# A change to a kernel

A Trainium2 kernel in raw Bass. Each change is traced through the code before it is run; then its result is given, and at the end why.

## The inputs

From the reference program:

~~~python
D_MODEL = 1024
BATCH = 1
SEQ = 512
DEPTH = 2
D_MIX = D_MODEL
LRU_WIDTH = D_MIX // 4
LRU_BLOCKS = 4
LRU_BLOCK_W = LRU_WIDTH // LRU_BLOCKS
CONV_WIDTH = 4
LRU_C = 8.0
MLA_HEADS = 6
MLA_NOPE = 64
MLA_ROPE = 32
MLA_V = 64
MLA_Q_RANK = 192
MLA_KV_RANK = 128
NSA_HEADS = 6
NSA_KV_HEADS = 2
NSA_GROUP = NSA_HEADS // NSA_KV_HEADS
NSA_HEAD_DIM = 64
NSA_KV = NSA_KV_HEADS * NSA_HEAD_DIM
CMP_LEN = 32
CMP_STRIDE = 16
CMP_HIDDEN = 128
SEL_LEN = 64
SEL_TOPK = 16
WINDOW = 512
FORCE_BONUS = 1.0e3
Q_BLOCK = 128
D_FF = 2816
N_EXPERTS = 8
TOP_K = 2
D_FF_EXPERT = 1408
N_DENSE = (DEPTH + 1) // 2
N_MOE = DEPTH // 2
ROPE_THETA = 10000.0
EPS = 1e-6
NEG_INF = -1.0e30
IN_SPLITS = (LRU_WIDTH, LRU_WIDTH,
             MLA_Q_RANK, MLA_KV_RANK, MLA_ROPE,
             NSA_HEADS * NSA_HEAD_DIM, NSA_KV, NSA_KV, NSA_KV, NSA_KV, NSA_KV, NSA_KV, 3 * NSA_HEADS)
IN_COLS = sum(IN_SPLITS)
kernel_name = 'hymba_style_lru_mla_nsa_moe_block'
~~~

The reference program's inputs, by name, type and shape:

~~~text
x: float32 [1, 512, 1024]
norm_mix: float32 [2, 1024]
w_in: float32 [2, 1024, 2034]
lru_conv_w: float32 [2, 4, 256]
lru_conv_b: float32 [2, 256]
lru_wa: float32 [2, 4, 64, 64]
lru_ba: float32 [2, 256]
lru_wx: float32 [2, 4, 64, 64]
lru_bx: float32 [2, 256]
lru_lambda: float32 [2, 256]
mla_q_norm: float32 [2, 192]
mla_w_uq: float32 [2, 192, 576]
mla_kv_norm: float32 [2, 128]
mla_w_ukv: float32 [2, 128, 768]
nsa_cmp_pos: float32 [2, 2, 32, 64]
nsa_cmp_w1: float32 [2, 2, 2048, 128]
nsa_cmp_w2: float32 [2, 2, 128, 64]
nsa_gate_b: float32 [2, 18]
w_out: float32 [2, 1024, 1024]
norm_ffn: float32 [2, 1024]
ffn_w_gate: float32 [1, 1024, 2816]
ffn_w_up: float32 [1, 1024, 2816]
ffn_w_down: float32 [1, 2816, 1024]
router_w: float32 [1, 1024, 8]
moe_w_gate: float32 [1, 8, 1024, 1408]
moe_w_up: float32 [1, 8, 1024, 1408]
moe_w_down: float32 [1, 8, 1408, 1024]
norm_final: float32 [1024]
~~~

## The kernel

This version passes the check below. Parts that the changes do not touch are left out, as marked.

~~~python
from contextlib import ExitStack
import concourse.bass as bass
from concourse import mybir
ALU = mybir.AluOpType
ACT = mybir.ActivationFunctionType
F32 = mybir.dt.float32
BF16 = mybir.dt.bfloat16
F16 = mybir.dt.float16
I32 = mybir.dt.int32
AX_X = mybir.AxisListType.X
P = 128
T = 512
TT = T // P
DM = 1024
KC = DM // P
DEPTH = 2
# ... lines 17 to 21 left out
NOPE, ROPE, HD = 64, 32, 64
# ... lines 23 to 30 left out
FE = 1408
# ... lines 32 to 48 left out
NF = len(FEAT)
# ... lines 50 to 69 left out
NW = NF + KC
GELU_ROOT = 0.7978845608028654
TANH_DUO, FINISH_DUO = 12, 14
WS, WR = 2, 3
# ... lines 74 to 80 left out
NPP = _at
# ... lines 82 to 87 left out
ITEMS = 2 * TT
# ... lines 89 to 95 left out
def trunk(nc, io, known):
    with ExitStack() as ctx:
# ... lines 98 to 106 left out
        def signal(family, *item, by=1):
            raised[family] = raised.get(family, 0) + by
            raised_to[(family,) + item] = raised[family]
            return sem_of(family), by
        def ready(family, *item):
            return sem_of(family), known[(family,) + item] if known else 1
# ... lines 113 to 119 left out
        ident = sb("ident", P)
        identb = sb("identb", P // 2)[:, :].bitcast(BF16)
        identh = sb("identh", P // 2)[:, :].bitcast(F16)
        lower = sb("lower", P)
        rot64 = sb("rot64", P)
        rot32 = sb("rot32", ROPE)
        ones = sb("ones", P)
        causal = sb("causal", T)
# ... lines 128 to 132 left out
        eps = sb("eps", 1)
        trig = sb("trig", 4 * T)
        cos64, sin64, cos32, sin32 = (trig[:, i * T:(i + 1) * T] for i in range(4))
        pp = sb("pp", DEPTH * NPP)
# ... lines 137 to 148 left out
        wring_hi, wring_lo = (v[:, :].bitcast(F16).rearrange("p (s k m) -> p s k m", s=WR, k=KC)
# ... lines 150 to 211 left out
        sq = room(2 * T).rearrange("p (s t) -> p s t", s=2)
        rms, rstd = room(T), room(T)
        early, early_sq = tmp[:, 2, :], tmp[:, 3, :]
# ... lines 215 to 271 left out
        bank = [ctx.enter_context(nc.psum_tensor(f"bank{i}", [P, T], F32)) for i in range(8)]
        RING = 8
# ... lines 274 to 276 left out
        ring_of = {}
        last_reader = {}
        dense_sems = ("gate_mm", "up_mm", "silu", "product", "act_ready", "down_mm", "y_added", "hi_ready", "lo_ready",
# ... lines 280 to 283 left out
        moe_sems = ("hi_ready", "lo_ready", "up_mm", "down_mm", "silu", "product", "act_ready", "y_out", "turned_mm",
# ... lines 285 to 293 left out
        def par(l, name, i=0, n=1):
            a = l * NPP + PC[name] + i
            return pp[:, a:a + n]
        def roped_tensor(name, c):
            return {"q": qn[:, c, :], "kc": kcT, "ks": ksT, "kw": kwT, "kpe": kpe[NOPE:DQK, :]}[name]
        def feat_index(name, c):
            return [(f[0], f[1]) for f in FEAT].index((name, c))
        still = identb.unsqueeze(1).broadcast_to([P, TT, P])
        def spare(pe, n, b, w, x):
# ... lines 303 to 311 stand in the diff
                for f in range(FC):
                    slot = f % GS
                    pe.wait_ge(D["lo_ready"], e * FC + f + 1)
                    pe.wait_ge(D["product"], e * FC + FC + last_in(2, f) + 1)
                    def gate_or_up(g, k):
                        return product(bank[2 * (f % 2) + g][:, :], gu_hi[:, slot, g, k, :], gu_lo[:, slot, g, k, :],
                                       hh[:, k, :], hl[:, k, :], k == 0, k == KC - 1)
                    if f == 0:
                        for k in range(KC):
                            pe.wait_ge(*ready("hl", 0, "ffn", k))
                            gate_mm = gate_or_up(0, k)
                            if k == KC - 1:
                                gate_mm.then_inc(D["gate_mm"], 1)
                            up_mm = gate_or_up(1, k)
                        up_mm.then_inc(D["up_mm"], 1)
                    else:
                        for k in range(KC):
                            gate_mm = gate_or_up(0, k)
                        gate_mm.then_inc(D["gate_mm"], 1)
                        for k in range(KC):
                            up_mm = gate_or_up(1, k)
                        up_mm.then_inc(D["up_mm"], 1)
                pe.wait_ge(D["wd_lo_ready"], e * FC + 2 * FC)
                pe.wait_ge(D["y_added"], e * KC + KC - 4 + 1)
                spare(pe, 8, bank[4], wd_hi[:, 0, 0:P], wd_hi[:, 0, 0:T])
                pe.wait_ge(D["act_ready"], e * FC + FC)
                for m in range(KC):
                    pe.wait_ge(D["y_added"], e * KC + KC + m - 4 + 1)
                    for f in range(FC):
                        mm = product(bank[4 + m % 4][:, :], wd_hi[:, f, m * P:(m + 1) * P],
                                     wd_lo[:, f, m * P:(m + 1) * P], act_hi[:, f, :], act_lo[:, f, :],
# ... lines 343 to 352 stand in the diff
                for i in range(TT):
                    t = slice(i * P, (i + 1) * P)
                    out = b[:, i * NE:(i + 1) * NE]
                    pe.matmul(out, hh[:, k, t], wrt_hi[:, k, :], start=(k == 0 and i == 0), stop=False,
                              skip_group_check=True)
                    pe.matmul(out, hh[:, k, t], wrt_lo[:, k, :], start=False, stop=False, skip_group_check=True)
                    mm = pe.matmul(out, hl[:, k, t], wrt_hi[:, k, :], start=False, stop=(k == KC - 1),
                                   skip_group_check=True)
                if k == KC - 1:
                    mm.then_inc(*signal("router_mm"))
                for i in range(TT):
                    ring_of[("tok_h", i)] = 4 + i
                    mm = pe.transpose(bank[4 + i][:, :].bitcast(BF16)[:, k * P:(k + 1) * P],
                                      hh[:, k, i * P:(i + 1) * P], identb)
                    if k == KC - 1:
                        mm.then_inc(*signal("tok_h_mm", i))
                if k < KC - 1:
                    spare(pe, 3, beside, identb, still)
            def turn_half(src, family, unit, dtype):
                for i in range(TT):
                    b = take((family, i), (family, i), 4)[:, :].bitcast(dtype)
                    for k in range(KC):
                        mm = pe.transpose(b[:, k * P:(k + 1) * P], src[:, k, i * P:(i + 1) * P], unit)
                    mm.then_inc(*signal(family + "_mm", i))
            b = take(("count",), ("places",), 4)
            spare(pe, 9, b, identb, still)
            pe.wait_ge(*ready("sel"))
            pe.wait_ge(*ready("counters"))
            for j in range(TT):
                mm = pe.matmul(b[:, TT * NE:(TT + 1) * NE], onesb, selb[:, j, :], start=(j == 0), stop=(j == TT - 1))
            for i in range(TT):
                for j in range(i + 1):
                    mm = pe.matmul(b[:, i * NE:(i + 1) * NE], lowerb if j == i else onesb, selb[:, j, :],
                                   start=(j == 0), stop=(j == i))
            mm.then_inc(*signal("count_mm"))
            turn_half(hl, "tok_l", identh, F16)
# ... lines 389 to 422 left out
        def experts_pe(pe, product):
# ... lines 424 to 476 left out
            def up_stream(G):
# ... lines 478 to 481 left out
                pe.wait_ge(M["product"], FC + G - 1)
# ... lines 483 to 531 left out
            with pe.If(over > 0):
                pe.wait_ge(M["gathered"], NE * KC)
                pe.wait_ge(M["product"], FC + NG)
                pe.wait_ge(M["turned"], TURNED[NE])
                pe.wait_ge(M["turned_last"], 1)
                with pe.Fori(1, ROUNDS) as r:
                    with pe.Fori(0, NE) as e:
# ... lines 539 to 549 left out
                        for f in range(FC):
                            pe.wait_ge(M["lo_ready"], n * FC + FC + f + 1)
                            pe.wait_ge(M["product"], n * FC + FC + last_in(2, f) + 1)
# ... lines 553 to 557 left out
                        pe.wait_ge(M["product"], n * FC + 2 * FC)
# ... lines 559 to 570 left out
        def experts_act(act):
# ... lines 572 to 579 left out
            def result(j, cap):
                out, src = results_part(j, cap)
                act.activation(out, src, ACT.Copy, scale=1.0 / (SW * SX)).then_inc(M["y_out"], 1)
            def turned(j, b, cap, by):
                out, src = turned_part(j, b, cap)
                act.copy(out, src).then_inc(M["turned"], by)
# ... lines 586 to 602 left out
            for G in range(NG):
                n, f = divmod(G, FC)
                act.wait_ge(M["up_mm"], G + 1)
                if G >= 2:
                    act.wait_ge(M["product"], FC + G - 1)
# ... lines 608 to 646 left out
            with act.If(over > 0):
                act.wait_ge(M["down_mm"], FC + NG)
                act.wait_ge(M["stored_last"], STORED[NE] - STORED[NE - 1])
                with act.Fori(1, ROUNDS) as r:
                    with act.Fori(0, NE) as e:
# ... lines 652 to 661 left out
                        for f in range(FC):
                            act.wait_ge(M["up_mm"], n * FC + f + 1)
                            act.wait_ge(M["product"], n * FC + FC + last_in(2, f) + 1)
# ... lines 665 to 679 left out
        def experts_dve(dve, places):
# ... lines 681 to 697 left out
            def split_product(b, two, three, cap, n_product, n_split):
                dve.scalar_tensor_tensor(out=eaf[:, two, 0:cap], in0=b[:, cap:2 * cap], scalar=1.0 / SW,
                                         in1=esg[:, two, 0:cap], op0=ALU.mult, op1=ALU.mult).then_inc(M["product"], 1)
                dve.wait_ge(M["product"], n_product)
# ... lines 702 to 794 left out
        def _(pe):
            place = [0]
            def take(job, reader, banks=RING):
                at = place[0] % banks
                place[0] = at + 1
                if at in last_reader:
                    pe.wait_ge(*ready(*last_reader[at]))
                last_reader[at] = reader
                ring_of[job] = at
                return bank[at]
            def emptied(*banks):
                for at in banks:
                    pe.wait_ge(*ready(*last_reader[at]))
            def norm_sum(tag, chunks, rows):
                b = take(("ssq",) + tag, ("rms",) + tag)
                for k in range(chunks):
                    pe.wait_ge(*ready("sq", *tag, k))
# ... lines 812 to 823 stand in the diff
                return pe.matmul(out, w_lo, x_hi, start=False, stop=last)
            pe.sem_inc(D["up_mm"], FC)
            pe.sem_inc(D["down_mm"], KC)
            pe.sem_inc(M["down_mm"], FC)
            pe.wait_ge(*ready("first_consts"))
            for l in range(DEPTH):
                place[0] = 1
# ... lines 831 to 847 stand in the diff
                            name, c, rows, p0 = FEAT[j]
                            J = NW * l + j
                            mm = product(pair[j][p0:p0 + rows, :], wring_hi[:, J % WR, k, 0:rows],
                                         wring_lo[:, J % WR, k, 0:rows], hh[:, k, :], hl[:, k, :], k == 0, k == KC - 1)
                            if k == KC - 1:
                                mm.then_inc(*signal("w_used", J))
                def hidden_beside(step, which):
# ... lines 855 to 857 left out
                    b = take(("hid", l, s), ("hid", l, s))
# ... lines 859 to 866 left out
                def feat(j):
# ... lines 868 to 872 left out
                    b = take(("feat", l, j), ("feat", l, j))
                    J = NW * l + j
                    pe.wait_ge(*ready("w_lo", J))
                    hidden = hidden_beside("feat", j)
                    for k in range(KC):
                        for _ in zip(range(LP // KC), hidden):
                            pass
                        mm = product(b[p0:p0 + rows, :], wring_hi[:, J % WR, k, 0:rows],
                                     wring_lo[:, J % WR, k, 0:rows], hh[:, k, :], hl[:, k, :], k == 0, k == KC - 1)
                    mm.then_inc(*signal("w_used", J))
                def tok(i):
                    if i == 0:
                        pe.wait_ge(*ready("wtok_lo", l))
                    b = take(("tok", l, i), ("tok", l, i))
                    t = slice(i * P, (i + 1) * P)
                    hidden = hidden_beside("tok", i)
                    for k in range(KC):
                        for _ in zip(range(LP // KC), hidden):
                            pass
                        mm = product(b[:, 0:TOKW], hh[:, k, t], hl[:, k, t], wtok_hi[:, k, :], wtok_lo[:, k, :],
                                     k == 0, k == KC - 1)
                    mm.then_inc(*signal("tok_mm", l, i))
                def rope_turn(which):
                    name, c = which
                    src = roped_tensor(name, c)
# ... lines 898 to 900 left out
                    b = take(("rot", l, name, c), ("roped", l, name, c))
                    pe.wait_ge(*(ready("kpe_up", l) if name == "kpe" else ready("feat", l, feat_index(name, c))))
                    if name == "kpe":
                        mm = pe.matmul(b[NOPE:DQK, :], rot32[NOPE:DQK, :], src, start=True, stop=True)
                    else:
                        mm = pe.matmul(b[:, :], rot64[:, :], src, start=True, stop=True)
# ... lines 907 to 909 left out
                def uq(h):
# ... lines 911 to 913 left out
                    b = take(("uq", l, h), ("qrope", l, h))
# ... lines 915 to 917 left out
                def uk(j):
                    if j == 0:
                        pe.wait_ge(*ready("latent", l, "kv", 0))
                    b = take(("uk", l, j), ("uk", l, 2 * j + 1))
# ... lines 922 to 999 left out
                def turn(g):
                    u, i = divmod(g, TT)
                    if 0 < g < TT:
                        spare(pe, 2, out_bank[0], identb, still)
                    for ab in range(2):
# ... lines 1005 to 1010 left out
                        for kb in range(i + 1):
                            at = kb if ab == 0 else i - kb
                            mm = pe.transpose(turn_bank[n % 2][:, at * P:(at + 1) * P],
                                              Pt[u % 2][:, ab, OFF[i] + kb * P:OFF[i] + (kb + 1) * P],
                                              ident[:, :])
                        mm.then_inc(*signal("pt_mm", l, n))
                def values(u, kb):
# ... lines 1018 to 1020 left out
                    if opens and kb == 0:
# ... lines 1022 to 1024 left out
                        if before is not None:
                            pe.wait_ge(*ready("mix", l, before))
# ... lines 1027 to 1055 left out
                for m in range(KC):
                    J = NW * l + NF + m
                    b = take(("out", l, m), ("x_mixed", l, m))
                    pe.wait_ge(*ready("w_lo", J))
                    if m == 0:
                        spare(pe, 7, b, wring_hi[:, J % WR, 0, :], wring_hi[:, J % WR, 0:4, :])
                        pe.wait_ge(*ready("mix", l, 4))
                        pe.wait_ge(*ready("lru_out", l, LC - 1))
                    for k in range(KC):
                        mm = product(b[:, :], wring_hi[:, J % WR, k, :], wring_lo[:, J % WR, k, :], mixh[:, k, :],
                                     mixl[:, k, :], k == 0, k == KC - 1)
# ... lines 1067 to 1075 stand in the diff
        def _(act):
            norms = []
            def squares(tag, parts):
                for k, (src, r, wait) in enumerate(parts):
                    if wait is not None:
                        act.wait_ge(*wait)
                    if k >= 2:
                        act.wait_ge(*ready("ssq", *tag, k - 2))
                    act.activation(sq[0:r, k % 2, :], src, ACT.Square).then_inc(*signal("sq", *tag, k))
            def root(tag, parts, width):
                act.wait_ge(*ready("ssq", *tag, parts - 1))
# ... lines 1087 to 1093 stand in the diff
                root(tag, len(parts), width)
            def halves(tag):
                for k in range(KC):
                    act.wait_ge(*ready("hf", *tag, k))
                    act.activation(hh[:, k, :], hf[:, k % 2, :], ACT.Copy,
                                   scale=SX).then_inc(*signal("hh", *tag, k))
            def w_hi(J):
                act.wait_ge(*ready(f"wstage{J % WS}", J))
                if J >= WR:
                    act.wait_ge(*ready("w_used", J - WR))
                act.activation(wring_hi[:, J % WR, :, :], wstage[:, J % WS, :, :], ACT.Copy,
# ... lines 1105 to 1113 left out
            def dense_half(e, ahead):
                for f in range(FC):
                    act.wait_ge(D["gate_mm"], e * FC + f + 1)
                    act.wait_ge(D["product"], e * FC + FC + last_in(2, f) + 1)
                    act.activation(sg[:, f % 2, :], bank[2 * (f % 2)][:, :], ACT.Silu,
                                   scale=1.0 / (SW * SX)).then_inc(D["silu"], 1)
                    if f + LEAD < FC:
                        gu_hi_part(e, f + LEAD)
# ... lines 1122 to 1128 stand in the diff
                if l > 0:
                    for J in range(NW * l, NW * l + WS):
                        w_hi(J)
                act.activation(rms[:, 0:1], eps[:, 0:1], ACT.Sqrt)
                if l == 0:
                    for k in range(KC):
# ... lines 1135 to 1138 left out
                        act.activation(first_sq(k), xT[:, k, :], ACT.Square).then_inc(*signal("sq", l, "mix", k))
                    for J in range(WS):
                        w_hi(J)
                else:
                    squares((l, "mix"), [(xT[:, KC - 1, :], P, x_ready(l, 0))])
                root((l, "mix"), 1, DM)
                halves((l, "mix"))
                for J in range(NW * l + WS, NW * l + WR):
# ... lines 1147 to 1150 left out
                def feat(j):
                    name, c, rows, p0 = FEAT[j]
                    act.wait_ge(*ready("w_used", NW * l + j))
                    b = bank[ring_of[("feat", l, j)]]
# ... lines 1155 to 1161 left out
                    if j < NF - 1:
                        w_hi(NW * l + j + WR)
# ... lines 1164 to 1169 left out
                def tok(i):
                    act.wait_ge(*ready("tok_mm", l, i))
                    act.activation(vtok[:, i, :], bank[ring_of[("tok", l, i)]][:, 0:TOKW], ACT.Copy,
                                   scale=1.0 / (SW * SX)).then_inc(*signal("tok", l, i))
                def latent_squares(which):
# ... lines 1175 to 1177 left out
                    else:
                        act.wait_ge(*ready("feat", l, feat_index("kvdn", 0)))
                        act.wait_ge(*ready("ssq", l, "q", 0))
# ... lines 1181 to 1183 left out
                def uq(h):
                    act.wait_ge(*ready("uq_mm", l, h))
                    act.activation(qh[0:DQK, h, :], bank[ring_of[("uq", l, h)]][0:DQK, :], ACT.Copy,
                                   scale=SCALE_MLA).then_inc(*signal("uq", l, h))
                def uk(j):
                    act.wait_ge(*ready("uk_mm", l, j))
                    b = bank[ring_of[("uk", l, j)]]
# ... lines 1191 to 1193 left out
                def uv(i):
# ... lines 1195 to 1197 left out
                    act.copy(vm[:, i, :], bank[ring_of[("uv", l, i)]][:, 0:HEADS * HD]).then_inc(*signal("uv", l, i))
                def compress_hidden(s):
# ... lines 1200 to 1202 left out
                    act.activation(hid, bank[ring_of[("hid", l, s)]][:, 0:2 * NCMP],
# ... lines 1204 to 1218 left out
                def lru_gates(c):
# ... lines 1220 to 1222 left out
                    act.activation(sq[:, c, :], bank[ring_of[("lru", l, c, 0)]][:, :], ACT.Sigmoid,
                                   bias=par(l, "ba", c)).then_inc(*signal("lru", l, c, 0))
                    act.wait_ge(*ready("lru_mm", l, c, 1))
                    act.activation([rms, rstd][c], bank[ring_of[("lru", l, c, 1)]][:, :], ACT.Sigmoid,
                                   bias=par(l, "bx", c)).then_inc(*signal("lru", l, c, 1))
# ... lines 1228 to 1238 left out
                def lru_root(_):
                    for c in range(LC):
                        act.wait_ge(*ready("lru_step", "square", l, c))
                        act.activation(tmp[:, 2 + c, :], tmp[:, 2 + c, :],
                                       ACT.Sqrt).then_inc(*signal("lru_root", l, c))
                def turn_cmp(_):
                    for h in range(HEADS):
                        act.wait_ge(*ready("pct_mm", l, h))
                        act.copy(PTc[0:NCMP, h, :],
                                 bank[ring_of[("pct", l, h)]][0:NCMP, :]).then_inc(*signal("pct", l, h))
# ... lines 1249 to 1256 left out
                def exps(g):
# ... lines 1258 to 1261 left out
                    for ab in range(2):
                        n, N, at = 2 * g + ab, (i + 1) * P, 2 * i + ab
                        act.wait_ge(*ready("nmx", l, n))
                        act.activation(Pt[u % 2][:, ab, OFF[i]:OFF[i] + N], score_bank[n % 4][:, 0:N], ACT.Exp,
                                       bias=nmx[:, n % 8:n % 8 + 1], scale=-1.0,
                                       accum_out=ssum[:, u % 2, at:at + 1]).then_inc(*signal("p", l, n))
# ... lines 1268 to 1277 left out
                for g in range(ND + 3):
                    if g < ND:
                        exps(g)
                    if g == 2:
                        w_hi(NW * l + NF - 1 + WR)
# ... lines 1283 to 1286 left out
                for m in range(WR, KC):
                    w_hi(NW * l + NF + m)
# ... lines 1289 to 1295 left out
                act.activation(rms[:, 0:1], eps[:, 0:1], ACT.Sqrt)
                norm_rms((l, "ffn"), [(xT[:, KC - 1, :], P, ready("x_mixed", l, KC - 1))], DM)
                halves((l, "ffn"))
# ... lines 1299 to 1308 left out
                else:
                    for family, tok_, dtype in (("tok_h", tok_h, BF16), ("tok_l", tok_l, F16)):
                        for i in range(TT):
                            act.wait_ge(*ready(family + "_mm", i))
                            act.copy(tok_[:, i, :], bank[ring_of[(family, i)]][:, :].bitcast(dtype)
                                     ).then_inc(*signal(family, i))
                    experts_act(act)
            act.activation(rms_row[:, 0:1], eps[:, 0:1], ACT.Sqrt)
            for i in range(TT):
# ... lines 1318 to 1321 left out
                act.activation(rms_row[:, i:i + 1], total[:, i:i + 1], ACT.Sqrt, bias=eps[:, 0:1],
# ... lines 1323 to 1328 left out
        def _(dve):
            chained = sem("dve_chained")
            chain = [0]
            def link(ins):
                chain[0] += 1
                ins.then_inc(chained, 1)
# ... lines 1335 to 1346 stand in the diff
                if name == "hf":
                    lower_half(tag, KC - 1)
            def lower_half(tag, k):
                dve.wait_ge(*ready("hh", *tag, k))
                dve.scalar_tensor_tensor(out=hl[:, k, :], in0=hf[:, k % 2, :], scalar=SX, in1=hh[:, k, :],
                                         op0=ALU.mult, op1=ALU.subtract).then_inc(*signal("hl", *tag, k))
            def w_remainder(J):
                dve.wait_ge(*ready("w_hi", J))
                dve.scalar_tensor_tensor(out=wring_lo[:, J % WR, :, :], in0=wstage[:, J % WS, :, :], scalar=SW,
                                         in1=wring_hi[:, J % WR, :, :], op0=ALU.mult,
                                         op1=ALU.subtract).then_inc(*signal("w_lo", J))
            def keep(chunk, src, label):
                link(dve.tensor_scalar(mixh[:, chunk, :], src, SX, None, ALU.mult))
                dve.scalar_tensor_tensor(out=mixl[:, chunk, :], in0=src, scalar=SX, in1=mixh[:, chunk, :],
                                         op0=ALU.mult, op1=ALU.subtract).then_inc(*signal(*label))
            def rope(dst, src, rotated, cos, sin, a, b, label):
                link(dve.tensor_tensor(a, src, cos, ALU.mult))
                link(dve.tensor_tensor(b, rotated, sin, ALU.mult))
                if dst.shape != a.shape:
                    a, b = (v.unsqueeze(1).broadcast_to(list(dst.shape)) for v in (a, b))
                dve.tensor_tensor(dst, a, b, ALU.add).then_inc(*signal(*label))
# ... lines 1368 to 1378 left out
            def dense_half(e, ahead):
                for f in range(FC):
# ... lines 1381 to 1384 left out
                    dve.scalar_tensor_tensor(out=af[:, f % 2, :], in0=bank[2 * (f % 2) + 1][:, :],
                                             scalar=1.0 / SW, in1=sg[:, f % 2, :], op0=ALU.mult,
                                             op1=ALU.mult).then_inc(D["product"], 1)
                    dve.wait_ge(D["product"], e * FC + FC + f + 1)
# ... lines 1389 to 1398 left out
                for m in range(KC):
                    if not ahead and m >= KC - WS:
                        w_remainder(NW + m - (KC - WS))
# ... lines 1402 to 1405 left out
            dve.sem_inc(D["product"], FC)
            dve.sem_inc(D["y_added"], KC)
            dve.sem_inc(D["wd_lo_ready"], FC)
            dve.sem_inc(M["product"], FC)
            dve.sem_inc(M["lo_ready"], FC)
            dve.wait_ge(*ready("first_consts"))
            for l in range(DEPTH):
                if l == 0:
                    for k in range(1, KC):
                        dve.wait_ge(*ready("sq", l, "mix", k))
                        if k >= 2:
                            dve.wait_ge(*ready("summed", k - 1))
                        dve.tensor_tensor(early, first_sq(0) if k == 1 else early, first_sq(k),
# ... lines 1419 to 1421 left out
                normed((l, "mix"), [(hf[:, k % 2, :], xT[:, k, :], par(l, "norm_mix", k), P) for k in range(KC)], "hf")
# ... lines 1423 to 1470 left out
                def rope_step(which):
                    name, c = which
                    src = roped_tensor(name, c)
# ... lines 1474 to 1538 left out
                def cmp_probs(_):
# ... lines 1540 to 1549 left out
                    dve.reciprocal(ginv, gates).then_inc(*signal("ginv", l))
# ... lines 1551 to 1588 left out
                def scale(g):
# ... lines 1590 to 1600 left out
                    dve.reciprocal(r, r).then_inc(*signal("scale", l, g))
                    dve.wait_ge(*ready("scale", l, g))
                def scaled(n):
                    u, at = divmod(n, ITEMS)
# ... lines 1605 to 1629 left out
                for m in range(KC):
                    dve.wait_ge(*ready("w_used", NW * l + NF + m))
# ... lines 1632 to 1655 left out
                else:
# ... lines 1657 to 1671 left out
                    dve.tensor_tensor(lg, lg, rmx.unsqueeze(2).broadcast_to([P, TT, NE]),
# ... lines 1673 to 1675 left out
                    b = bank[ring_of[("count",)]]
# ... lines 1677 to 1680 left out
                    link(dve.tensor_tensor(cmp3, rank.unsqueeze(1).broadcast_to(square),
                                           rank.unsqueeze(2).broadcast_to(square), ALU.is_gt))
                    link(dve.tensor_reduce(rank, cmp3, AX_X, ALU.add))
                    link(dve.tensor_tensor(perm, rank.unsqueeze(1).broadcast_to(square),
                                           index.unsqueeze(2).broadcast_to(square), ALU.is_equal))
                    link(dve.tensor_tensor(cmp3, perm, index.unsqueeze(1).broadcast_to(square), ALU.mult))
                    link(dve.tensor_reduce(load, cmp3, AX_X, ALU.add))
                    dve.tensor_copy(order[:, :], load).then_inc(*signal("order"))
                    def by_rank(out, of_expert):
                        link(dve.tensor_tensor(cmp1, of_expert.unsqueeze(2).broadcast_to(full),
                                               perm.unsqueeze(1).broadcast_to(full), ALU.mult))
# ... lines 1692 to 1697 left out
                    def places():
# ... lines 1699 to 1701 left out
                        link(dve.reciprocal(rsm, rsm))
                        link(dve.tensor_tensor(lg, gate, rsm.unsqueeze(2).broadcast_to([P, TT, NE]), ALU.mult))
# ... lines 1704 to 1712 left out
                        for which, at, out in ((key_first, 0, gate_first), (key_second, TT, gate_second)):
                            link(dve.tensor_tensor(pick, key, which.unsqueeze(2).broadcast_to([P, TT, NE]), ALU.is_equal))
                            link(dve.tensor_tensor(pick, pick, gate, ALU.mult))
                            link(dve.tensor_reduce(out, pick, AX_X, ALU.add))
                            dve.tensor_scalar(row_index[:, at:at + TT], which, -1.0, None,
                                              ALU.add).then_inc(*signal("rows"))
                        link(dve.tensor_tensor(cmp3, count.unsqueeze(1).broadcast_to(square), perm, ALU.mult))
# ... lines 1720 to 1730 left out
            for i in range(TT + 1):
# ... lines 1732 to 1736 left out
                if i >= 1:
# ... lines 1738 to 1740 left out
                    if i == 1:
                        dve.reciprocal(rstd_row[:, 0:1], rms_row[:, 0:1]).then_inc(*signal("row_rstd"))
                        continue
                    link(dve.reciprocal(rstd_row[:, i - 1:i], rms_row[:, i - 1:i]))
                    dve.wait_ge(*ready("second_added", i - 1))
                    dve.scalar_tensor_tensor(out=first_row[i - 1], in0=second_row[i - 1], scalar=rstd_row[:, i - 1:i],
                                             in1=gfin, op0=ALU.mult, op1=ALU.mult).then_inc(*signal("out", i - 1))
        @block.gpsimd
        def _(pool):
            pool.wait_ge(*ready("consts"))
            pool.tensor_copy(identb, ident[:, :]).then_inc(*signal("by_pool", "unit"))
            pool.tensor_copy(identh, ident[:, :]).then_inc(*signal("by_pool", "unit"))
            pool.memset(iota[:, :], 0.0).then_inc(*signal("by_pool", "zeros"))
            pool.wait_ge(*ready("by_pool", "zeros"))
            def early_squares(tag, wait):
                for k in range(KC - 1):
                    pool.wait_ge(*wait(k))
                    if k == 0:
                        pool.tensor_tensor(early, xT[:, k, :], xT[:, k, :], ALU.mult).then_inc(*signal("early", *tag, k))
                        continue
                    if k >= 2:
                        pool.wait_ge(*ready("early", *tag, k - 1))
                    pool.tensor_tensor(early_sq, xT[:, k, :], xT[:, k, :], ALU.mult).then_inc(*signal("early_sq", *tag, k))
                    pool.wait_ge(*ready("early_sq", *tag, k))
                    pool.wait_ge(*ready("early", *tag, k - 1))
                    pool.tensor_tensor(early, early, early_sq, ALU.add).then_inc(*signal("early", *tag, k))
            for l in range(DEPTH):
                if l > 0:
                    early_squares((l, "mix"), lambda k: (D["y_added"], KC * HALVES + k + 1))
                for s, src in enumerate((kcT, vcT)):
# ... lines 1771 to 1775 left out
                    for g in range(2):
                        rows = src[g * HD:(g + 1) * HD, :]
# ... lines 1778 to 1788 left out
                if l == 0:
                    pool.wait_ge(*ready("nmx", l, 0))
                    blank = results_dram.rearrange("(p a) d -> p (a d)", p=P).rearrange("p (a n) -> p a n", n=256)
                    for a in range(0, blank.shape[1], 16):
                        n = min(16, blank.shape[1] - a)
                        pool.dma_start(blank[:, a:a + n, :], iota[:, 0:256].unsqueeze(1).broadcast_to([P, n, 256])
                                       ).then_inc(*signal("blank", by=16))
                pool.wait_ge(*ready("lru_out", l, LC - 1))
                early_squares((l, "ffn"), lambda k: ready("x_mixed", l, k))
                if l == 1:
                    pool.wait_ge(*ready("late_consts"))
                    pool.tensor_copy(lowerb, lower[:, :]).then_inc(*signal("counters"))
                    pool.tensor_copy(onesb, ones[:, :]).then_inc(*signal("counters"))
# ... lines 1802 to 1814 left out
            pool.tensor_tensor(first_row[0], first_row[0], gfin, ALU.mult).then_inc(*signal("by_pool", "out"))
        @block.sync
        def _(sp):
            for k in range(0, KC, 2):
                sp.dma_start(xT[:, k:k + 2, :], io["x"][:, k * T:(k + 2) * T].rearrange("p (k t) -> p k t", k=2)
                             ).then_inc(*signal(f"x_loaded{k // 2}", by=16))
            def chunk(J):
                if J >= WS:
                    sp.wait_ge(*ready("w_lo", J - WS))
# ... lines 1824 to 1830 stand in the diff
            for l in range(DEPTH):
                if l > 0:
                    sp.wait_ge(*x_ready(l, 0))
                for J in range(NW * l + WS, NW * (l + 1)):
                    chunk(J)
                    j = J - NW * l
# ... lines 1837 to 1847 left out
                    if j == 8 and l == 1:
                        sp.wait_ge(*ready("blank"))
                        sp.dma_start(iota[:, :], io["iota"]).then_inc(*signal("late_consts", by=16))
                        for name, dst in (("lower", lower), ("tri", tri), ("byrank", byrank)):
                            sp.dma_start(dst[:, :], io[name]).then_inc(*signal("late_consts", by=16))
# ... lines 1853 to 1864 left out
                for J in range(NW * (l + 1), NW * (l + 1) + WS):
# ... lines 1866 to 1871 left out
def tables(np):
    t = {}
    pos = np.arange(T, dtype=np.float32)
    def rope(d, rows, at):
# ... lines 1876 to 1880 left out
        for a in range(at, at + rows, d):
# ... lines 1882 to 1884 left out
    t["cos64"], t["sin64"] = rope(HD, P, 0)
    t["cos32"], t["sin32"] = rope(ROPE, ROPE, NOPE)
    t["sin32"][DQK:UQ] = t["sin32"][NOPE:DQK]
    t["ident"] = np.eye(P, dtype=np.float32)
    r = np.arange(P)
    t["rot64"] = (r[:, None] == (r ^ 32)[None, :]).astype(np.float32)
    t["rot32"] = ((r[:, None] % ROPE) == (np.arange(ROPE) ^ 16)[None, :]).astype(np.float32)
    t["ones"] = np.ones((P, P), np.float32)
# ... lines 1893 to 1896 left out
    t["causal"] = np.zeros((P, T), np.float32)
    t["causal"][:, T - P:] = np.where(r[None, :] <= r[:, None], 0.0, NEG)
# ... lines 1899 to 1904 left out
    t["eps"] = np.full((P, 1), EPS, np.float32)
    return t
def kernel(x, norm_mix, w_in, lru_conv_w, lru_conv_b, lru_wa, lru_ba, lru_wx, lru_bx, lru_lambda,
# ... lines 1908 to 1913 left out
    A = np.asarray
# ... lines 1915 to 1919 left out
    pp = np.zeros((P, DEPTH, NPP), np.float32)
# ... lines 1921 to 1940 left out
    for l in range(DEPTH):
        w = w_in[l].reshape(KC, P, -1).transpose(1, 0, 2)
        for j, (name, c, rows, p0) in enumerate(FEAT):
            at = where[name][0] + c * P
# ... lines 1945 to 1975 left out
    dense = [A(v)[0].reshape(DM, 2, FE).transpose(1, 0, 2) for v in (ffn_w_gate, ffn_w_up)]
# ... lines 1977 to 1995 left out
~~~

## The check

Each version is built for the chip and then run in the instruction-level simulator with its race detector on. The run must end, and the outputs must be finite and agree with the reference within bounds. A version can fail by a data race, a semaphore race, a deadlock, NaN or inf, wrong values, a read of memory that it has not written, or a refusal by the build. The simulator fills memory that was never written with NaN and refuses most reads of bytes that still belong to an earlier tile.

## Change 1, to the kernel above

~~~diff
--- before.py
+++ after.py
@@ -303,9 +303,12 @@
             for _ in range(n):
                 pe.matmul(b[:, :].rearrange("p (k n) -> p k n", k=TT) if len(x.shape) == 3 else b[:, :], w, x,
                           start=True, stop=True)
-        def dense(pe, product):
+        rows_bank = {(0, "mix"): 0, (1, "mix"): 0, (0, "ffn"): 6, (1, "ffn"): 3}
+        def dense(pe, product, spread):
             pe.wait_ge(*ready(*last_reader[RING - 1]))
-            spare(pe, 26, bank[RING - 1], identb, still)
+            spare(pe, 4, bank[RING - 1], identb, still)
+            spread((0, "ffn"))
+            spare(pe, 7, bank[RING - 1], identb, still)
             for reader in last_reader.values():
                 pe.wait_ge(*ready(*reader))
             with pe.Fori(0, HALVES) as e:
@@ -343,10 +346,12 @@
                                      f == 0, f == FC - 1)
                     mm.then_inc(D["down_mm"], 1)
             pe.wait_ge(D["y_added"], KC * (HALVES + 1))
-        def route(pe, take, product):
+        def route(pe, take, product, spread):
             b = take(("router",), ("lg",), 4)
             pe.wait_ge(*ready("router_lo"))
-            spare(pe, 26, b, identb, still)
+            spare(pe, 4, b, identb, still)
+            spread((1, "ffn"))
+            spare(pe, 7, b, identb, still)
             beside = bank[(ring_of[("router",)] + 1) % 4]
             for k in range(KC):
                 pe.wait_ge(*ready("hl", 1, "ffn", k))
@@ -812,12 +817,24 @@
                     r = rows[k]
                     pe.matmul(b[:, :], ones[0:r, :], sq[0:r, k % 2, :], start=(k == 0),
                               stop=(k == chunks - 1)).then_inc(*signal("ssq", *tag, k))
+            def token_sums(b, squares_, first):
+                for i in range(TT):
+                    mm = pe.matmul(b[:, i:i + 1], squares_[:, i * P:(i + 1) * P], ones[:, 0:1], start=first and i == 0,
+                                   stop=True, skip_group_check=True)
+                return mm
+            def spread(tag):
+                at = rows_bank[tag]
+                if at in last_reader:
+                    pe.wait_ge(*ready(*last_reader[at]))
+                pe.wait_ge(*ready("rstd", "diagonal", *tag))
+                pe.matmul(bank[at][:, :], ones[:, :], sq[:, 1, :], start=True,
+                          stop=True).then_inc(*signal("ssq", "spread", *tag))
             def norm_sum_late(tag):
                 b = take(("ssq",) + tag, ("rms",) + tag)
                 pe.wait_ge(*ready("early", *tag, KC - 2))
-                pe.matmul(b[:, :], ones[:, :], early, start=True, stop=False)
+                token_sums(b, early, True)
                 pe.wait_ge(*ready("sq", *tag, 0))
-                pe.matmul(b[:, :], ones[:, :], sq[:, 0, :], start=False, stop=True).then_inc(*signal("ssq", *tag, 0))
+                token_sums(b, sq[:, 0, :], False).then_inc(*signal("ssq", *tag, 0))
             def product(out, w_hi, w_lo, x_hi, x_lo, first, last):
                 pe.matmul(out, w_hi, x_hi, start=first, stop=False)
                 pe.matmul(out, w_hi, x_lo, start=False, stop=False)
@@ -831,17 +848,20 @@
                 if l == 0:
                     b = take(("ssq", l, "mix"), ("rms", l, "mix"))
                     pe.wait_ge(*ready("summed", KC - 1))
-                    pe.matmul(b[:, :], ones[:, :], early, start=True, stop=True).then_inc(*signal("ssq", l, "mix", 0))
+                    token_sums(b, early, True).then_inc(*signal("ssq", l, "mix", 0))
                 else:
                     norm_sum_late((l, "mix"))
                 def first_feats():
                     pair = [take(("feat", l, j), ("feat", l, j)) for j in range(2)]
                     if l == 0:
-                        spare(pe, 6, pair[0], ones[:, :], early)
+                        spare(pe, 1, pair[0], ones[:, :], early)
+                    else:
+                        spare(pe, 4, pair[0], wring_hi[:, NW * l % WR, 0, :], wring_hi[:, NW * l % WR, 0:4, :])
+                    spread((l, "mix"))
                     for j in range(2):
                         pe.wait_ge(*ready("w_lo", NW * l + j))
                     if l > 0:
-                        spare(pe, 26, pair[0], wring_hi[:, NW * l % WR, 0, :], wring_hi[:, NW * l % WR, 0:4, :])
+                        spare(pe, 7, pair[0], wring_hi[:, NW * l % WR, 0, :], wring_hi[:, NW * l % WR, 0:4, :])
                     for k in range(KC):
                         pe.wait_ge(*ready("hl", l, "mix", k))
                         for j in range(2):
@@ -1067,9 +1087,9 @@
                     mm.then_inc(*signal("w_used", J))
                 norm_sum_late((l, "ffn"))
                 if l == 0:
-                    dense(pe, product)
+                    dense(pe, product, spread)
                 else:
-                    route(pe, take, product)
+                    route(pe, take, product, spread)
                     pe.wait_ge(*ready("places"))
                     experts_pe(pe, product)
         @block.scalar
@@ -1087,7 +1107,8 @@
                 if norms:
                     act.wait_ge(*ready("rstd", *norms[-1]))
                 norms.append(tag)
-                act.activation(rms[:, :], bank[ring_of[("ssq",) + tag]][:, :], ACT.Sqrt, bias=eps[:, 0:1],
+                n = TT if tag in rows_bank else T
+                act.activation(rms[:, 0:n], bank[ring_of[("ssq",) + tag]][:, 0:n], ACT.Sqrt, bias=eps[:, 0:1],
                                scale=1.0 / width).then_inc(*signal("rms", *tag))
             def norm_rms(tag, parts, width):
                 squares(tag, parts)
@@ -1122,7 +1143,7 @@
                         wd_hi_part(e, f + LEAD)
                     elif ahead:
                         gu_hi_part(e + 1, f + LEAD - FC)
-            for name, dst in (("eps", eps), ("ones", ones), ("pp", pp)):
+            for name, dst in (("eps", eps), ("ones", ones), ("pp", pp), ("ident", ident)):
                 act.dma_start(dst[:, :], io[name]).then_inc(*signal("first_consts", by=16))
             act.wait_ge(*ready("first_consts"))
             for l in range(DEPTH):
@@ -1335,12 +1356,24 @@
                 dve.wait_ge(chained, chain[0])
             def normed(tag, parts, name):
                 dve.wait_ge(*ready("rms", *tag))
-                dve.reciprocal(rstd, rms).then_inc(*signal("rstd", *tag))
-                dve.wait_ge(*ready("rstd", *tag))
+                inverse = rstd
+                if tag in rows_bank:
+                    dve.reciprocal(rstd[:, 0:TT], rms[:, 0:TT]).then_inc(*signal("rstd", *tag))
+                    dve.wait_ge(*ready("rstd", *tag))
+                    blocks = [P, TT, P]
+                    dve.tensor_tensor(sq[:, 1, :].rearrange("p (i t) -> p i t", i=TT),
+                                      ident[:, :].unsqueeze(1).broadcast_to(blocks),
+                                      rstd[:, 0:TT].unsqueeze(2).broadcast_to(blocks),
+                                      ALU.mult).then_inc(*signal("rstd", "diagonal", *tag))
+                    dve.wait_ge(*ready("ssq", "spread", *tag))
+                    inverse = bank[rows_bank[tag]]
+                else:
+                    dve.reciprocal(rstd, rms).then_inc(*signal("rstd", *tag))
+                    dve.wait_ge(*ready("rstd", *tag))
                 for k, (dst, src, gain, r) in enumerate(parts):
                     if name == "hf" and k >= 2:
                         dve.wait_ge(*ready("hl", *tag, k - 2))
-                    dve.scalar_tensor_tensor(out=dst, in0=src, scalar=gain, in1=rstd[0:r, :], op0=ALU.mult,
+                    dve.scalar_tensor_tensor(out=dst, in0=src, scalar=gain, in1=inverse[0:r, :], op0=ALU.mult,
                                              op1=ALU.mult).then_inc(*signal(name, *tag, k))
                     if name == "hf" and k >= 1:
                         lower_half(tag, k - 1)
@@ -1824,7 +1857,7 @@
                 sp.dma_start(wstage[:, J % WS, :, :], io["w_chunk"][J]).then_inc(*signal(f"wstage{J % WS}", J, by=16))
             for J in range(WS):
                 chunk(J)
-            for name, dst in (("ident", ident), ("causal", causal), ("rot64", rot64), ("rot32", rot32), ("cos64", cos64),
+            for name, dst in (("causal", causal), ("rot64", rot64), ("rot32", rot32), ("cos64", cos64),
                               ("sin64", sin64), ("cos32", cos32), ("sin32", sin32), ("crow", crow)):
                 sp.dma_start(dst[:, :], io[name]).then_inc(*signal("consts", by=16))
             sp.dma_start(cmask, io["cmask"]).then_inc(*signal("consts", by=16))
~~~

### Trace

**Step 1. Hunks in order.**
- `dense` and `route` take `spread`. The 26 spares become 4, then `spread`, then 7. `rows_bank` gives bank 0 to both mix norms, 6 to (0, "ffn") and 3 to (1, "ffn").
- `token_sums` writes PSUM columns 0..3. `spread` writes a whole bank from `ones` and `sq[:, 1, :]`, raising `ssq`.
- `norm_sum_late` and the layer 0 sum use `token_sums`. `first_feats` calls `spread`, with fewer spares.
- `root` works on 4 columns for tags in `rows_bank`.
- The ACT constant loads gain `ident` under `first_consts`.
- `normed` takes a [128,4] reciprocal, builds a diagonal in `sq[:, 1, :]` from `ident`, waits for the spread and reads the bank as `inverse`.
- The SP load list under `consts` loses `ident`.

**Step 2. Column sums and accumulation bits.** For i=0..3, `b[:, i:i + 1]` receives stationary `squares_[:, i*128:(i+1)*128]` against `ones[:, 0:1]`. That is a [128,1] result: the sum over features for 128 tokens, one token per partition.

`start=first and i == 0` is true only for the first column. Does that break columns 1 to 3? The Trainium skill's PSUM page says `first_mm` clears the bits of the whole bank on the written quadrants. M is 128, so all four quadrants are cleared. Columns 1 to 3 then find clear bits and overwrite. In `norm_sum_late` the second call passes `False`, and all four columns, now set, accumulate. The signal sits on the last matmul, and matmuls complete in order. The sums are right.

**Step 3. The norm value.** `root` writes `rms[:, 0:4]` from `bank[...][:, 0:4]`, and the reciprocal uses the same four columns. The diagonal at (p, i, t) is `ident[p, t] * rstd[p, i]`, so `ones.T @ diag` puts rstd of token i*128+t on every partition at column i*128+t. This is the layout that the old `rstd` had. The matmul is [128,128] by [128,512], exactly one bank. The multiply in `normed` then has one SBUF tensor, one pointer scalar and one PSUM tensor, within the limit of one PSUM tensor input. The values agree.

**Step 4. Signals of the new handshake.** On DVE, `rstd` is raised for the tag and then for "diagonal". PE waits for `ready("rstd", "diagonal", *tag)`, the higher count. PE raises `ssq` for (tag, 0) and then "spread", and DVE waits for the latter.

Can they wait in a circle? For (0, "mix"), PE reaches `spread` before waiting for any `w_lo` or `hl`. In `dense`, the call stands before the loop that waits for `last_reader.values()`, which includes `rms`. In `route`, it stands before `hl`. DVE needs `rms`, which needs `ssq` 0, already issued, and after the first norm also the previous norm's `rstd`, which DVE has raised earlier. No cycle appears in the printed lines.

**Step 5. Bank 0 for mix.** With `place[0] = 1`, the ssq bank is 1 and `pair` takes 2 and 3. Bank 0 is free at layer 0, so `at in last_reader` is false. Later takes use 4, 5, 6 and 7, then 0, with no recorded reader. Could a later matmul overwrite bank 0 while DVE still reads it? `first_feats` waits for `hl` k=7 first. That `hl` waits for `hh` 7, which waits for `hf` 7, the last DVE read of the bank. The order holds.

At layer 1, `norm_sum_late` waits for `early`, which gpsimd starts only after the dense output counts, and dense ends with `pe.wait_ge(D["y_added"], KC * (HALVES + 1))`. Bank 0 is free then.

**Step 6. Banks 6 and 3 for ffn.** `spread` waits for the bank's last recorded reader. Dense gate and up matmuls use banks 0 to 3, and the first down matmuls wait for `act_ready`, long after every `hl`. Bank 6 is safe there.

In `route`, is bank 3 ever `beside` or the router's own bank while DVE reads it? `take(("router",), ("lg",), 4)` depends on a place count whose takes are partly left out, so this cannot be settled on the printed lines.

**Step 7. `sq[:, 1, :]`.** PE reads the diagonal before any `hf`. ACT's next use of that slot comes after `halves`, hence after `hf`, which DVE issues only after "spread". The late norms have one ACT square, in slot 0. `first_sq` is left out, but DVE waits for each `sq` k and the last use of those buffers precedes `summed`, `ssq` and `rms`. No conflict is shown.

**Step 8. Who writes `ident`, and who reads it.** The new writer is `act.dma_start(dst[:, :], io[name]).then_inc(*signal("first_consts", by=16))`, the fourth load. Readers that wait for that family:
- DVE has `dve.wait_ge(*ready("first_consts"))` before its layer loop, so the diagonal is ordered.
- PE has the same wait before its loop, so its transposes by `ident` are ordered.

The third reader is gpsimd:
- `pool.wait_ge(*ready("consts"))`
- `pool.tensor_copy(identb, ident[:, :])`
- `pool.tensor_copy(identh, ident[:, :])`

Those lines are contiguous, and the only wait is for `consts`. Before the change SP's list carried `ident` under `consts`. Now that list begins with `causal`, and no `ident` load raises `consts`.

Does reaching the full `consts` count imply that the `ident` load landed, by some indirect chain? SP issues the x loads, then `chunk(J)` for J below WS=2, where `if J >= WS` skips the wait, then the `consts` loads. SP waits for nothing along that run, so neither ACT nor DVE stands between.

Could the two queues supply the order? The DMA page says nothing orders DMAs across the 16 engines and that the ordering an author has is the completion semaphore. The strongly ordered increment covers only earlier writes on that SDMA engine, and SP's issue is not ordered against ACT's. `consts` can reach its total while `ident` is still being written.

Lines 1837 to 1847 are left out. A `consts` load there, behind a `chunk` waiting for `w_lo`, could give a chain, but none is printed.

**Step 9. Consequence.** The ACT-queue DMA write of `ident` and two gpsimd reads of the same SBUF bytes have no order between them. ACT's loads are issued early and may well land first in time, in which case the values are right, but the race detector judges order, not luck. If the copy did come first, `identb` and `identh` would carry unwritten bytes.

**Step 10. Forecast.** The arithmetic, the accumulation bits and the handshake close. The unseen place count behind bank 3 remains a lesser doubt. The fault met first is at the start of the gpsimd program: `ident` moved to `first_consts` while its copier still waits for `consts`. A data race on `ident` is expected.

Verdict before the run: it fails with a data race (chance of passing: 8 in 100).

### Result

The version failed with a data race.

~~~text
RaceCondition: Single-core race (core 0)
READ(ident) without proper synchronization with prior op WRITE(ident) that updates first_consts to 64, but this READ only waited on first_consts >= 0. The prior op is SDMA packets on HWDGE queue of Activation (qActDynamicHW) engines 0,1,2,3,4,5,6,7,8,9,10,11,12,13,14,15 (#3 on engine 0).
Prior Instruction I-11999 : ACT DMACopy out=[dt.float32@ident_set:[[128, 128], [1, 128]]] in=[dt.float32@in_ident_set:[[128, 128], [1, 128]]] queue=qActDynamicHW mode=Copy oob_is_err=True cce_op=AluOpType.bypass single_packet=False ant_dge_precooked=True  update:S[first_consts]+=16
Current Instruction I-17444 :  PL TensorCopy wait:S[consts]>=144 out=[dt.bfloat16@identb_set:[[128, 128], [1, 128]]] in=[dt.float32@ident_set:[[128, 128], [1, 128]]]  update:S[by_pool]++1
~~~

## Trying a fix

Step 8 found this fault. The message's write is ACT's `ident` load, the fourth, which brings `first_consts` to 64; the read is gpsimd's copy into `identb`, which waited only for `consts` at 144 and for `first_consts` at 0. The repair adds the missing wait before both copies.

~~~diff
--- before.py
+++ after.py
@@ -1782,4 +1782,5 @@
         def _(pool):
             pool.wait_ge(*ready("consts"))
+            pool.wait_ge(*ready("first_consts"))
             pool.tensor_copy(identb, ident[:, :]).then_inc(*signal("by_pool", "unit"))
             pool.tensor_copy(identh, ident[:, :]).then_inc(*signal("by_pool", "unit"))
~~~

With `first_consts` at its full count, all four ACT loads have landed before gpsimd reads `ident`, so both copies are ordered. ACT waits for nothing printed before issuing those loads, so the added wait cannot close a circle. The `consts` wait is kept. The remaining risk is a second fault that the first hid: the reader of bank 3 in `route`, whose place count rests on left-out lines, or a left-out reader of `ident` or `sq`. Chance of passing: 80 in 100.

The patched version passed the check.

The run confirms that the one added wait orders both gpsimd copies after the load of `ident`; the patched version was not run on a chip. It cures the fault and keeps the whole change. Gpsimd's start now also waits for `eps`, `ones` and `pp`, which share the family. The printed PE and DVE programs already wait for `first_consts`, so no other printed place needs mending.

## Why change 1 failed

The rule that decides is the Trainium skill's, from its DMA page: nothing orders DMAs across the 16 engines, and it is the full completion count of a load's own semaphore that says that its data landed. Before the change `ident` was among the loads counted under `consts`, so gpsimd's one wait covered it. After it, the load raises `first_consts`, for which gpsimd did not wait, directly or through another signal. A chip is exposed too: a late load would put stale bytes in `identb` and `identh`.

The trace in hindsight. The verdict before the run was right, and step 8 decided it.

Step 8 left open a `consts` load in unprinted lines. The count settles this: the SP list holds eight loads, `cmask` makes nine, and 9 × 16 = 144 is the whole of what gpsimd waited for, so there is no tenth.

Step 6 left bank 3 unsettled because the place count is partly left out, and step 7 rested partly on the left-out `first_sq`. The patched version keeps that code unchanged and passed, so the check found no fault in either.

To carry over. When a change moves a constant's load to another queue and semaphore family, list every engine that reads the constant and check that each waits for the new family's full count, or for a signal raised after such a wait, including a reader that the diff does not touch.
